# A change to a kernel

A Trainium2 kernel in raw Bass. Each change is traced through the code before it is run; then its result is given, and at the end why.

## The inputs

From the reference program:

~~~python
D_MODEL = 1024
BATCH = 1
SEQ = 256
DEPTH = 1
CHUNK = 64
HEAD_DIM = 64
N_BRANCH = 4
BRANCH_WIDTH = D_MODEL // N_BRANCH
CONV_WIDTH = 3
SC_WIDTH = BRANCH_WIDTH
SB_HEADS = BRANCH_WIDTH // HEAD_DIM
SB_WIDTH = SB_HEADS * HEAD_DIM
SB_BLOCK = 128
RW_HEADS = BRANCH_WIDTH // HEAD_DIM
RW_WIDTH = RW_HEADS * HEAD_DIM
RW_DECAY_LORA = 64
RW_A_LORA = 64
RW_GATE_LORA = 128
RW_GN_EPS = 64e-5
RW_DECAY_SCALE = math.exp(-0.5)
SG_GROUPS = 4
SG_WIDTH = BRANCH_WIDTH
SG_GROUP_WIDTH = SG_WIDTH // SG_GROUPS
SG_CHUNK = 128
D_FF = ((8 * D_MODEL // 3 + 127) // 128) * 128
RMS_EPS = 1e-6
LN_EPS = 1e-5
SC_OFF = 0
SB_OFF = SC_OFF + 3 * SC_WIDTH
RW_OFF = SB_OFF + 3 * SB_WIDTH
RW_COLS = 3 * RW_WIDTH + RW_DECAY_LORA + RW_A_LORA + RW_GATE_LORA
SG_OFF = RW_OFF + RW_COLS
GATE_OFF = SG_OFF + 2 * SG_WIDTH
IN_COLS = GATE_OFF + N_BRANCH * D_MODEL
N_META = 16
NORM_EPS = 1e-6
SSM_WIDTH = D_MODEL // 2
SSM_GROUP = 16
SSM_GROUPS = SSM_WIDTH // SSM_GROUP
SSM_STATE = 64
def setup_inputs(seed=0):
    out = dict(first_inputs(seed))
    for name, value in second_inputs(seed + 1).items():
        if name != "x":
            out[name + "_2"] = value
    return out
def setup_inputs(seed=0):
    import zlib
    import numpy as np
    out = dict(_drawn_inputs(seed))
    spreads = {}
    factors = {'rw_w2': 2.784,
     'rw_a0': 4.538,
     'rw_k_k': 29.028,
     'rw_k_a': 4.3,
     'rw_gn_g': 4.486,
     'rw_gn_b': 8.0,
     'sg_ln_g': 8.0,
     'sg_ln_b': 46.047,
     'sg_b': 4.116,
     'ssm_a_re_2': 64.0,
     'ssm_a_im_2': 41.152,
     'ssm_log_dt_2': 42.104,
     'ssm_b_re_2': 50.36,
     'ssm_b_im_2': 51.648,
     'ssm_c_re_2': 50.368,
     'ssm_c_im_2': 51.184,
     'ssm_w_glu_2': 9.986,
     'ssm_b_glu_2': 64.0,
     'ml_conv_b_2': 3.068,
     'ml_norm_g_2': 4.722,
     'norm2_g_2': 13.486,
     'final_norm_g_2': 7.885,
     'ml_skip_2': 3.424}
    for name, (base, spread) in spreads.items():
        noise = np.random.default_rng([zlib.crc32(name.encode()), seed]).standard_normal(out[name].shape)
        drawn = base * np.exp(spread * noise) if base else spread * noise
        out[name] = jnp.asarray(drawn.astype(out[name].dtype))
    for name, factor in factors.items():
        out[name] = (out[name] * factor).astype(out[name].dtype)
    return out
~~~

## The kernel

This version passes the check below. Parts that the changes do not touch are left out, as marked.

~~~python
from contextlib import ExitStack
import concourse.bass as bass
from concourse import mybir
P = 128
T = 256
M = 16
TT = T + M
D = 1024
KT = D // P
FT = 2816 // P
EARLY = 8
ARENA_PARTS = (0, 5888, 17152, 25344, (P + EARLY) * T)
SLOTS = 8
# ... lines 14 to 59 left out
class Own:
    def __init__(self, eng, steps):
        self.eng, self.steps, self.n = eng, steps, 0
    def link(self, ins):
        self.n += 1
        ins.then_inc(self.steps, 1)
        self.eng.wait_ge(self.steps, self.n)
# ... lines 67 to 69 left out
def build(nc, out, stream, x_t, meta_t, cols, first, second, last, keep):
    with ExitStack() as ctx:
# ... lines 72 to 97 left out
        psum = ctx.enter_context(nc.psum_tensor("psum", [P, 8 * 512], F32))
        bank = [psum[:, i * 512:(i + 1) * 512] for i in range(8)]
# ... lines 100 to 104 left out
        used = [S(f"slot_used{s}") for s in range(SLOTS)]
        drained = [S(f"bank_free{b}") for b in range(8)]
        fill = Ring()
        vec, sca, poo = Own(nc.vector, S("vector_step")), Own(nc.scalar, S("scalar_step")), Own(nc.gpsimd, S("pool_step"))
        def load(sp, slots, rounds=1):
            n, base = len(slots), fill.block
            def one(i):
                for q, s in enumerate(slots):
                    sp.wait_ge(used[s], fill.rounds[s] + i) if fill.rounds[s] else None
# ... lines 114 to 138 left out
        def project(pe, slots, banks, rounds, mats):
            def one(i):
                for q, s in enumerate(slots):
                    b, per, before = use_of(banks, q, len(slots))
                    pe.wait_ge(full[s], (i + pe_at.rounds[s] + 1) * 16)
                    pe.wait_ge(drained[b], i * per + pe_at.banks[b] + before + 1)
                    mats(q, ring[:, s, :].rearrange("p (k n) -> p k n", n=P), bank[b], i).then_inc(used[s], 1)
# ... lines 146 to 151 left out
        def evacuate(eng, slots, banks, rounds, take):
            def one(i):
                for q, s in enumerate(slots):
                    b, _, _ = use_of(banks, q, len(slots))
                    eng.wait_ge(used[s], i + ev_at.rounds[s] + 1)
# ... lines 157 to 190 left out
        def rms_norm(src, dst, gain, eps, squares, width=T, beside=None):
            n = normed["n"]
            before = normed["squares"]
# ... lines 194 to 196 left out
            with nc.Block() as block:
                @block.scalar
                def _(act):
                    for k in range(4):
                        nc.scalar.activation(squares[:, k, 0:width], src(k), ACT.Square).then_inc(sca.steps, 1)
# ... lines 202 to 208 left out
                def _(pe):
                    for k in range(4):
                        pe.wait_ge(sq, before + k + 1)
# ... lines 212 to 215 left out
                def _(dve):
# ... lines 217 to 219 left out
                    for k in range(4):
                        dve.wait_ge(sca.steps, sca.n - 3 + k)
# ... lines 222 to 344 left out
        with nc.Block() as block:
# ... lines 346 to 361 left out
            def _(pe):
# ... lines 363 to 365 left out
                def blocks(n):
# ... lines 367 to 377 left out
                    ins.then_inc(used[s], 1)
                def values(pair, tt):
# ... lines 380 to 387 left out
                    if tt:
                        ins.then_inc(used[s + 1], 1)
# ... lines 390 to 456 left out
            def _(dve):
# ... lines 458 to 460 left out
                v.memset(y[:, 0:2, :], 0.0).then_inc(vec.steps, 1)
# ... lines 462 to 469 left out
                def scaled(n):
                    dve.wait_ge(used[n % 8], n // 8 + 1)
# ... lines 472 to 808 left out
            def _(act):
# ... lines 810 to 830 left out
                for k in range(4):
                    for half in (0, 4):
                        nc.scalar.activation(squares[:, k + half, 0:T], x[:, k + half, :], ACT.Square).then_inc(sca.steps, 1)
# ... lines 834 to 852 left out
                def value_reads(pair, dst):
                    s = 5 + 2 * pair
                    act.wait_ge(used[s], 3)
                    for tt in range(2):
                        a.activation(dst[:, tt, :], bank[pair][:, tt * T:(tt + 1) * T], ACT.Identity,
                                     scale=token_scale_1[:, tt:tt + 1]).then_inc(drained[pair] if tt else used[s - 1], 1)
# ... lines 859 to 885 left out
                act.wait_ge(used[6], 3)
# ... lines 887 to 950 left out
        before = {s: pe_at.rounds[s] + 2 for s in range(SLOTS)}
# ... lines 952 to 954 left out
        def ff_block(n, i=0):
            if n < 0:
                return FF_FIRST[n + 4], before[FF_FIRST[n + 4]] + 1, block_base + n + 5
            if isinstance(i, int) and i == pairs:
                s = FF_LAST[n]
                return s, before[s] + 1, block_base + 4 + 6 * pairs + n + 1
            s = FF_SLOTS[n]
            return s, i + (before[s] + (s in FF_FIRST) + 1), i * 6 + (block_base + 4 + n + 1)
# ... lines 963 to 966 left out
        def ff_low(dve, n, i=0):
            s, filled, number = ff_block(n, i)
            dve.wait_ge(S("high"), number + split["apart"])
            nc.vector.tensor_tensor(low[:, s, :], ring[:, s, :], high[:, s, :].bitcast(F32), ALU.subtract)\
                .then_inc(S("low"), 1)
        x_summed, meta_scaled = S("am_a"), S("gn_root")
        last_slot, last_filled, _ = ff_block(1, pairs)
        xn_filled = [before[s] + (s in FF_FIRST) + pairs * (s in FF_SLOTS) + (s in FF_LAST) + 1 for s in range(4)]
        def xn_part_high(act, n):
            part_high(act, xn_block, n % 4, n // 4 + xn_filled[n % 4])
        with nc.Block() as block:
# ... lines 978 to 984 left out
            def _(pe):
# ... lines 986 to 992 left out
                def onto(m, ks):
# ... lines 994 to 1004 left out
                    if ks[-1] == KT - 1:
                        ins.then_inc(used[s], 1)
# ... lines 1007 to 1043 left out
                    act.wait_ge(drained[b], ev_at.banks[b] + k // 4 + 4)
                    nc.scalar.activation(h_high[:, k, :], x[:, k, :], ACT.Identity, scale=col("ffn_norm_g", k))\
                        .then_inc(S("h_rounded"), 1)
                    nc.scalar.activation(squares[:, k, 0:T], x[:, k, :], ACT.Square).then_inc(S("scalar_step"), 1)
                    if k in (5, 6):
                        ff_high(act, k - 9)
                sca.n += KT
                ff_high(act, -2)
            @block.gpsimd
            def _(pool):
                for k in range(4):
                    pool.wait_ge(S("scalar_step"), sca.n - 3 + k)
                    nc.gpsimd.tensor_tensor(squares[:, 4 + k, 0:T], squares[:, 4 + k, 0:T], squares[:, k, 0:T], ALU.add)\
                        .then_inc(S("norm_squares"), 1)
            @block.vector
            def _(dve):
                v = nc.vector
                def merge_one(n, q, b):
                    dve.wait_ge(S("gate_open"), n + 1)
                    vec.link(v.tensor_tensor(prod[:, 0:2, :], b[:, :].rearrange("p (c t) -> p c t", c=2),
                                             by_branch[:, 0:2, n, :], ALU.mult))
                    return v.tensor_tensor(prod[:, 2:4, :], b3(4 + q), by_branch[:, 2:4, n, :], ALU.mult)
                def merged_lower(k):
                    dve.wait_ge(merged_rounded, k + 2)
                    v.tensor_tensor(merged_low[:, k, :], merged[:, k, :], merged_high[:, k, :].bitcast(F32),
                                    ALU.subtract).then_inc(S("merged"), 1)
                def weights_low(m):
                    part_low(dve, v, o_high, W_O[m], o_base + m + 1)
                for half, slots in enumerate((range(4, 8), range(4))):
                    for q, s in enumerate(slots):
                        k = 4 * half + q
                        evacuate(dve, [s], [q], 1, lambda _, b, i: merge_one(k, q, b))
                        if k:
                            merged_lower(k - 1)
                        dve.wait_ge(drained[q], ev_at.banks[q] + 1)
                        vec.link(v.tensor_tensor(prod[:, 0:2, :], prod[:, 0:2, :], prod[:, 2:4, :], ALU.add))
                        vec.tell(v.tensor_tensor(merged[:, k, :], prod[:, 0, :], prod[:, 1, :], ALU.add), merged_sum, k + 2)
                        if k in (4, 6):
                            weights_low(k // 2 - 2)
                merged_lower(KT - 1)
                def x_low(k):
                    dve.wait_ge(S("h_rounded"), split["h"] + k + 1)
                    v.scalar_tensor_tensor(h_low[:, k, :], x[:, k, :], col("ffn_norm_g", k), h_high[:, k, :].bitcast(F32),
                                           ALU.mult, ALU.subtract).then_inc(S("h_parts"), 1)
                for k, s in enumerate(W_O):
                    if k + 2 < KT:
                        weights_low(k + 2)
                    evacuate(dve, [s], [k % 4], 1, lambda _, b, i: v.tensor_tensor(
# ... lines 1092 to 1098 stand in the diff
            split["blocks"] += 8
            assert block_base == split["blocks"] and all(before[s] == pe_at.rounds[s] for s in before)
            @block.sync
            def _(sp):
                sp.dma_start(meta, meta_t).then_inc(S("meta_in"), 16)
                load(sp, FF_SLOTS, pairs)
                load(sp, FF_LAST)
                load(sp, range(4))
                sp.wait_ge(S("meta_in"), 32)
            @block.tensor
            def _(pe):
                mm = nc.tensor.matmul
                def up(n, i=0):
                    j = n // 3 % 2 if n >= 0 else n // 2 % 2
                    if n >= 0:
                        pe.wait_ge(up_taken, i * 4 + (2 * j + 2))
                    for part in range(2):
                        s, _, number = ff_block(n + part, i)
                        b = bank[4 + 2 * j + part][:, 0:T]
                        pe.wait_ge(S("low"), number)
                        if n + part == -1:
                            pe.wait_ge(S("norm_mean"), n_norm + 1)
                        for k in range(KT):
                            w = slice(k * P, (k + 1) * P)
                            if n == -4 and part == 0:
                                pe.wait_ge(S("h_parts"), h_base + k + 1)
                            mm(b, high[:, s, w], h_high[:, k, :], start=k == 0, stop=False)
                            mm(b, high[:, s, w], h_low[:, k, :], start=False, stop=False)
                            ins = mm(b, low[:, s, w], h_high[:, k, :], start=False, stop=k == KT - 1)
                        ins.then_inc(used[s], 1)
                        if n == -4 and part == 0:
                            for k in range(4):
                                pe.wait_ge(S("norm_squares"), normed["squares"] + k + 1)
                                ins = mm(bank[7][:, 0:T], ones, squares[:, 4 + k, 0:T], start=k == 0, stop=k == 3)
                            ins.then_inc(S("norm_total"), 1)
                def down(n, i, j, last_one=False, first=False):
                    s, _, number = ff_block(n, i)
                    pe.wait_ge(S("low"), number)
                    pe.wait_ge(S("ff_hidden"), i * 2 + (j + 3))
                    for c in range(KT):
                        b, w = bank[c // 2][:, c % 2 * T:(c % 2 + 1) * T], slice(c * P, (c + 1) * P)
                        mm(b, high[:, s, w], hid_high[:, j, :], start=first and c % 2 == 0, stop=False)
                        mm(b, high[:, s, w], hid_low[:, j, :], start=False, stop=False)
                        ins = mm(b, low[:, s, w], hid_high[:, j, :], start=False, stop=last_one and c % 2 == 1)
                        if last_one and c in (1, 3, 5):
                            ins.then_inc(x_summed, 1)
                    ins.then_inc(used[s], 1)
                up(-4)
# ... lines 1147 to 1164 left out
            def _(dve):
# ... lines 1166 to 1168 left out
                def scale_up(i, j):
                    for part in range(2):
                        s = FF_SLOTS[3 * j + part]
                        dve.wait_ge(used[s], i + (before[s] + 1))
# ... lines 1173 to 1192 left out
                ff_low(dve, -1)
                dve.wait_ge(S("norm_root"), n_norm + 1)
                with dve.Fori(0, pairs) as i:
                    for j in range(2):
                        scale_up(i, j)
                        convolve(i, j)
                        for part in range(3):
                            ff_low(dve, 3 * j + part, i)
                scale_up(pairs, 0)
                convolve(pairs, 0)
                ff_low(dve, 0, pairs)
                scale_up(pairs, 1)
                convolve(pairs, 1)
                ff_low(dve, 1, pairs)
                gain_1, gain_2 = (par[:, at[n]:at[n] + KT] for n in ("final_norm_g", "norm1_g_2"))
                dve.wait_ge(S("meta_in"), 32)
                v.tensor_tensor(both_g, gain_1, gain_2, ALU.mult)
                v.tensor_tensor(meta_g, meta, gain_2.unsqueeze(2).broadcast_to([P, KT, M]), ALU.mult)\
                    .then_inc(meta_scaled, 1)
                v.tensor_tensor(meta_squares, meta, meta, ALU.mult)
                vec.link(v.tensor_tensor(both_square, gain_1, gain_1, ALU.mult))
                vec.link(v.tensor_scalar(both_square, both_square, RMS_EPS, None, ALU.add))
                for n in range(2):
                    part_low(dve, nc.vector, xn_block, n, split["blocks"] + 3 * FT + n + 1)
                v.tensor_copy(sums_of[:, :, 0:64], both_square.unsqueeze(2).broadcast_to([P, KT, 64]))
                v.tensor_copy(sums_of[:, :, 64:P], ones[:, 0:64].unsqueeze(1).broadcast_to([P, KT, 64]))
                v.memset(eps_row[0:64, :], RMS_EPS * RMS_EPS)
                v.memset(eps_row[64:P, :], RMS_EPS)
            @block.scalar
            def _(act):
                def silu(i, j):
                    act.wait_ge(S("up_read"), i * 2 + (j + 1))
                    nc.scalar.activation(conv[:, j, 0, :], conv[:, j, 0, :], ACT.Silu).then_inc(S("ff_silu"), 1)
                ff_high(act, -1)
                nc.scalar.activation(spare[:], ones[:, 0:1], ACT.Sqrt)
                act.wait_ge(S("norm_mean"), n_norm + 1)
                nc.scalar.activation(scale[:, 0:T], scale[:, 0:T], ACT.Sqrt).then_inc(S("norm_root"), 1)
                with act.Fori(0, pairs) as i:
                    for j in range(2):
                        ff_high(act, 3 * j, i)
                        silu(i, j)
                        ff_high(act, 3 * j + 1, i)
                        ff_high(act, 3 * j + 2, i)
                for j in range(2):
                    ff_high(act, j, pairs)
                    silu(pairs, j)
                for n in range(AHEAD):
                    xn_part_high(act, n)
            @block.gpsimd
            def _(pool):
                p = nc.gpsimd
                pool.sem_inc(S("ff_hidden"), 2)
# ... lines 1245 to 1253 stand in the diff
                                    ones.unsqueeze(1).broadcast_to([P, 2, P]), ALU.mult).then_inc(S("hid_step"), 1)
                    pool.wait_ge(S("hid_step"), i * 4 + (2 * j + 2))
                    p.tensor_tensor(hid_low[:, j, :], hid, hid_high[:, j, :].bitcast(F32), ALU.subtract)\
                        .then_inc(S("ff_hidden"), 1)
                with pool.Fori(0, pairs) as i:
                    hide(i, 0)
                    hide(i, 1)
                hide(pairs, 0)
                hide(pairs, 1)
            split["blocks"] += 3 * FT
            split["h"] += KT
            normed["squares"] += 4
            for tiles in (pe_at, ev_at):
                tiles.advance(FF_FIRST, 1, None)
                tiles.advance(FF_SLOTS, pairs, None)
                tiles.advance(FF_LAST, 1, None)
                for b in range(4):
                    tiles.banks[b] += 1
            n_norm = normed["n"]
            normed["n"] += 1
            a7 = Area(arena, a6.at)
            xm, us = a7.take(8, TT), a7.take(4, TT)
            zg = a7.take(24, T)
            s_at, s_size = offsets(SECOND)
            snd = a7.take(s_size)
            def g2(name, lo=0, n=None):
                return snd[:, s_at[name] + lo:s_at[name] + lo + (n or SECOND[name])]
            CT, OT = TT // 2, T // 2
            PAIRS = 8
            r1 = Area(arena)
            rows = r1.take(6, TT)
            small = r1.take(20, 16)
            colb = r1.take(3, 4)
            dmat = [r1.take(640), r1.take(640)]
            hg, hsq = r1.take(2, T), r1.take(2, T)
            den, h_sums, h_root, expc = r1.take(2, 1), r1.take(2, 1), r1.take(2, 1), r1.take(2, 4)
            ramp = r1.take(CT)
            k0 = r1.take(4, P)
            x_squares = Area(arena, 18560).take(8, T)
            P_BANKS = (4, 5, 6, 0, 1, 2, 3, 4, 5, 6, 0, 1)
            both = arena[:, a6.at:a6.at + 12 * TT].rearrange("p (c t) -> p c t", t=TT)
            assert r1.at <= 4992
            a8 = Area(arena, a7.at)
            er, ei = a8.take(16, CT), a8.take(16, CT)
            xc = a8.take(8, TT)
            assert a8.at <= 25344
            ca = a8.take(2, 512)
            ab = a8.take(2, 512)
# ... lines 1302 to 1309 left out
            qc, h_ml = xm, xm[:, :, M:TT]
# ... lines 1311 to 1357 left out
            def _(sp):
                sp.wait_ge(used[last_slot], last_filled)
# ... lines 1360 to 1394 left out
            def _(dve):
                v = nc.vector
                def step(ins):
                    vec.n += 1
                    ins.then_inc(vec.steps, 1)
                    return vec.n
# ... lines 1401 to 1416 left out
                for b in range(4):
                    if b < 3:
                        dve.wait_ge(x_summed, ONCE + b + 1)
                    else:
                        dve.wait_ge(used[last_slot], last_filled)
# ... lines 1422 to 1510 left out
                dve.wait_ge(used[3], projected)
# ... lines 1512 to 1531 left out
                vec.link(v.tensor_scalar(lf, lf, 0.0, None, ALU.min))
                vec.link(v.tensor_tensor(lf, lf, absf, ALU.subtract))
                one_row = ones[0:4, 0:1].broadcast_to([4, TT])
                vec.link(v.tensor_tensor_scan(cf, one_row, lf, 0.0, ALU.mult, ALU.add))
                vec.link(v.tensor_tensor_scan(mx, lf, ig, 0.0, ALU.add, ALU.max))
                vec.link(v.tensor_tensor(ig, ig, cf, ALU.subtract))
                vec.tell(v.tensor_tensor(cf, cf, mx, ALU.subtract), S("ml_rows"))
                dve.wait_ge(a_rows, ONCE + 1)
                dve.wait_ge(bt_read, ONCE + 1)
                are_b, aim_b = (bank[6 + n][:, :].rearrange("p (c n) -> p c n", c=4) for n in range(2))
                t2, t3 = (zt[:, n].rearrange("p a t -> p (a t)")[:, 0:512].rearrange("p (c n) -> p c n", c=4) for n in range(2))
                t0, t1 = (d[:, 0:512].rearrange("p (c n) -> p c n", c=4) for d in dmat)
                dve.wait_ge(k0_made, ONCE + 1)
                v.tensor_tensor(t0, are_b, b_re, ALU.mult)
                v.tensor_tensor(t1, aim_b, b_im, ALU.mult)
                v.tensor_tensor(t2, are_b, b_im, ALU.mult)
                vec.link(v.tensor_tensor(t3, aim_b, b_re, ALU.mult))
                v.tensor_tensor(ab_re, t0, t1, ALU.subtract)
                vec.tell(v.tensor_tensor(ab_im, t2, t3, ALU.add), ab_ready, ONCE + 1)
                dve.wait_ge(S("ml_cols"), 1)
                vec.tell(v.tensor_copy(colb, bank[5][:, 0:12].rearrange("p (s h) -> p s h", s=3)), S("ml_cols_read"))
                dve.wait_ge(S("ml_cols"), 2)
                vec.tell(v.tensor_copy(expc, bank[5][:, 16:24].rearrange("p (a h) -> p a h", a=2)), S("ml_cols_read"), 2)
                def rotate(p):
                    dve.wait_ge(S("bu_done"), p + 1)
                    cs, sn = er[:, 2 * p:2 * p + 2, :], ei[:, 2 * p:2 * p + 2, :]
                    xr, xi = (rot[:, n, :].rearrange("p (s t) -> p s t", s=2) for n in range(2))
                    q0, q1 = (rt[:, n, :].rearrange("p (s t) -> p s t", s=2) for n in range(2))
                    v.tensor_tensor(q0, bu_im, sn, ALU.mult)
                    real = step(v.tensor_tensor(xr, bu_re, cs, ALU.mult))
                    v.tensor_tensor(q1, bu_re, sn, ALU.mult)
                    v.tensor_tensor(xi, bu_im, cs, ALU.mult).then_inc(S("bu_turned"), 1)
                    dve.wait_ge(vec.steps, real)
                    step(v.tensor_tensor(xr, xr, q0, ALU.add))
                    dve.wait_ge(S("bu_turned"), p + 1)
                    vec.link(v.tensor_tensor(xi, xi, q1, ALU.subtract))
                def scan(p):
                    if p >= 2:
                        dve.wait_ge(S("s_ready"), p - 1)
                    for s in range(2):
                        r = sm(S_R2)[:, 2 * p + s:2 * p + s + 1].broadcast_to([P, CT])
                        for c in range(2):
                            xx = rot[:, c, s * CT:(s + 1) * CT]
                            ins = v.tensor_tensor_scan(zt[:, p % 2, 2 * c + s, :], r, xx, 0.0, ALU.mult, ALU.add)
                    vec.link(ins)
                    vec.tell(v.tensor_tensor(s_tmp[p % 2][:, 1], zt[:, p % 2, 2:4, CT - OT - 1:CT],
                                             er[:, 2 * p:2 * p + 2, CT - OT - 1:CT], ALU.mult), S("z_ready"), p + 1)
                def finish_y(c):
# ... lines 1580 to 1594 stand in the diff
                    d1, d2, dm = d[:, 0:T], d[:, T:T + P], d[0:M, 384:640]
                    dve.wait_ge(S("head_scores"), hh + 1)
                    v.scalar_tensor_tensor(d1, bank[2][:, 0:T], colb[:, 1, hh:hh + 1], g2("neg0"), ALU.add, ALU.add)
                    v.scalar_tensor_tensor(d2, bank[2][:, P:T], colb[:, 2, hh:hh + 1], g2("neg1", P, P), ALU.add, ALU.add)
# ... lines 1599 to 1610 stand in the diff
                        dve.wait_ge(S("z_sigmoid"), 1)
                    vec.tell(v.tensor_tensor(hg, by_token[:, :, 0:T], zsig[:, :, hh * T:(hh + 1) * T], ALU.mult),
                             head_gated, ONCE + hh + 1)
                    vec.link(v.tensor_scalar(den, by_token[:, :, T:T + 1], -1.0, None, ALU.mult))
# ... lines 1615 to 1628 stand in the diff
                a = nc.scalar
                qn = {"n": 0}
                def read_unit(dst, src):
                    act.wait_ge(S("qkv_done"), qn["n"] + 1)
                    a.activation(dst, src, ACT.Copy).then_inc(S("qkv_read"), 1)
                    qn["n"] += 1
                def silu(c):
                    act.wait_ge(S("ml_conv"), c + 1)
                    a.activation(xc[:, c, :], xc[:, c, :], ACT.Silu).then_inc(S("xc_ready"), 1)
                act.wait_ge(meta_scaled, ONCE + 1)
                a.activation(xn_high[:, :, 0:M], meta_g, ACT.Copy)
                for k in range(KT):
                    act.wait_ge(drained[k // 2], free_at[k // 2])
                    ins = a.activation(xn_high[:, k, M:TT], x[:, k, :], ACT.Identity, scale=both_g[:, k:k + 1])
                    if k % 2:
                        ins.then_inc(S("h_rounded"), 1)
                xn_part_high(act, 3)
                for b in range(4):
                    ins = a.activation(x_squares[:, 2 * b:2 * b + 2, :], x[:, 2 * b:2 * b + 2, :], ACT.Square)
                    if b % 2:
                        ins.then_inc(S("norm_squares"), 1)
                xn_part_high(act, 4)
                a.activation(spare[:], ones[:, 0:1], ACT.Sqrt)
                act.wait_ge(S("norm_mean"), n_norm + 1)
                a.activation(roots[:], roots[:], ACT.Sqrt).then_inc(S("norm_root"), 1)
                xn_part_high(act, 5)
                act.wait_ge(scale_spread, ONCE + 1)
                sca.tell(a.activation(scale[:, 0:TT], bank[7][:, 0:TT], ACT.Copy), scales_made, ONCE + 1)
                ldt = par[:, at["ssm_log_dt_2"]:at["ssm_log_dt_2"] + 16]
                sca.tell(a.activation(sm(S_DT), ldt, ACT.Exp), S("s5_dt"))
                for n in range(6, 12):
                    xn_part_high(act, n)
                silu(0)
                for k in range(8):
                    read_unit(vc[:, k, :], bank[2 + qn["n"] % 4][:, 0:TT])
                silu(1)
                silu(2)
                z_reads(act, 1)
                silu(3)
                for st in range(3):
                    for half in range(2):
                        n = M if st == 0 else P
                        read_unit(vt[0:n, st, 2 * half:2 * half + 2, 0:T],
                                  bank[2 + qn["n"] % 4][0:n, :].rearrange("p (h e) -> p h e", h=2))
                for c in range(4, 8):
                    silu(c)
                z_reads(act, 1)
                act.wait_ge(S("s5_angle"), 1)
# ... lines 1677 to 1702 left out
                act.wait_ge(poo.steps, k0_zeroed)
# ... lines 1704 to 1741 left out
            def _(pe):
# ... lines 1743 to 1827 left out
                for w in range(3):
                    pe.sem_inc(used[4 + w], 1)
# ... lines 1830 to 1895 left out
                for hh in range(4):
# ... lines 1897 to 1912 left out
                    if hh == 0:
                        pe.wait_ge(S("ml_cols_read"), 2)
                        pe.wait_ge(poo.steps, k0_zeroed)
# ... lines 1916 to 1963 left out
            def _(pe):
# ... lines 1965 to 1992 left out
                def onto(q, ks):
# ... lines 1994 to 1998 left out
                    if ks[-1] == KT - 1:
                        ins.then_inc(used[s], 1)
# ... lines 2001 to 2011 left out
            def _(act):
# ... lines 2013 to 2017 left out
                nc.scalar.activation(ml_high, h_ml, ACT.Copy).then_inc(S("h_rounded"), 1)
# ... lines 2019 to 2043 left out
            def _(dve):
                v = nc.vector
                dve.wait_ge(S("h_rounded"), split["h"] + 1)
                v.tensor_tensor(ml_low, h_ml, ml_high.bitcast(F32), ALU.subtract).then_inc(S("h_parts"), 1)
# ... lines 2048 to 2126 left out
            acts_in = [S(name) for name in ("gh_done", "gh_read")]
# ... lines 2128 to 2138 left out
            def eights(eng, count, one):
                if count >= 8:
                    with eng.Fori(0, count // 8) as i:
                        for q in range(8):
                            one(q, i)
                for q in range(count % 8):
                    one(q, count // 8)
# ... lines 2146 to 2159 left out
            def _(sp):
# ... lines 2161 to 2167 left out
                def fetch(q, i):
                    s = ring_slot(q)
                    sp.wait_ge(used[s], uses(q, i) - 1)
# ... lines 2171 to 2176 left out
                def acts_back(half, group):
                    src = kept[bass.ds(group, 1)].rearrange("a p q t -> (a p) (q t)")
                    dst = early[:, 4 * half:4 * half + 4, :].rearrange("p q t -> p (q t)")
                    sp.dma_start(dst, src).then_inc(acts_in[half], 16)
# ... lines 2181 to 2196 left out
                with sp.Fori(0, 15) as i:
                    for q in range(8):
                        if q == 0:
                            sp.wait_ge(S("gated"), i * 8 + 1)
                            acts_back(0, i * 2 + 1)
                        if q == 4:
                            sp.wait_ge(S("gated"), i * 8 + 4)
                            acts_back(1, i * 2 + 2)
                        fetch(q + 136, i)
                sp.wait_ge(S("gated"), 121)
                acts_back(0, 31)
            @block.tensor
            def _(pe):
# ... lines 2210 to 2264 left out
                for s in (1, 2):
                    pe.sem_inc(used[s], 1)
# ... lines 2267 to 2270 left out
                def whole(q, i):
# ... lines 2272 to 2278 left out
                    ins.then_inc(used[s], 1)
                def by_halves(q, i):
                    m, s, b = q - WHOLE, ring_slot(q), bank[U_BANKS[q % 2]]
                    pe.wait_ge(S("act_made"), i * 8 + (q + 1))
                    for k in range(KT):
                        if k % 4 == 0:
                            pe.wait_ge(S("half_low"), i * 16 + (2 * m + k // 4 + 1))
# ... lines 2286 to 2290 left out
                    ins.then_inc(used[s], 1)
# ... lines 2292 to 2302 left out
                eights(pe, WHOLE, whole)
# ... lines 2304 to 2311 left out
                eights(pe, QUADS, block_and_rows)
                eights(pe, PLAIN, lambda q, i: by_halves(q + WHOLE + 1 + QUADS, i))
                def values(q, i, last_one=False):
                    m, s = q + P - WHOLE, ring_slot(q + P)
                    pe.wait_ge(S("gated"), i * 8 + (q + 1))
                    for half, w in enumerate(halves):
                        pe.wait_ge(S("half_low"), i * 16 + (2 * m + half + 1))
# ... lines 2319 to 2327 left out
                    if not last_one:
                        ins.then_inc(used[s], 1)
                eights(pe, P - 1, values)
                values(7, P // 8 - 1, True)
            @block.scalar
            def _(act):
# ... lines 2334 to 2341 left out
                def half_high(q, i):
# ... lines 2343 to 2347 left out
                    if m >= 2:
                        act.wait_ge(used[ring_slot(q - 2)], uses(q - 2, i))
                    nc.scalar.activation(expert_high[:, m % 2, halves[1]], ring[:, s, halves[1]], ACT.Copy)\
                        .then_inc(S("half_high"), 1)
                def gelu(q, i):
                    act.wait_ge(used[ring_slot(q)], uses(q, i))
# ... lines 2354 to 2413 left out
                eights(act, QUADS, ahead_and_gates)
                eights(act, P - 2 - WHOLE - QUADS, ahead)
# ... lines 2416 to 2419 left out
                eights(act, P - 2, value_high)
            @block.gpsimd
            def _(pool):
                for m, s in enumerate(QS[AHEAD:]):
                    part_low(pool, nc.gpsimd, q_high, s, q_base + AHEAD + m + 1)
                eights(pool, WHOLE, lambda q, i: part_low(pool, nc.gpsimd, q_high, ring_slot(q),
                                                          i * 8 + (q_base + 16 + q + 1)))
            @block.vector
            def _(dve):
                v = nc.vector
                def step(ins):
                    vec.n += 1
                    ins.then_inc(vec.steps, 1)
                    return vec.n
                def top16(rows, width):
                    found = [step(v.max(val[:, 0:8], src)) for val, ind, src in rows]
                    for r, (val, ind, src) in enumerate(rows):
                        dve.wait_ge(vec.steps, found[r])
                        step(v.max_index(ind[:, 0:8], val[:, 0:8], src))
                        found[r] = step(v.match_replace(work[:, r, 0:width], val[:, 0:8], src, -3e38))
                    for r, (val, ind, src) in enumerate(rows):
                        dve.wait_ge(vec.steps, found[r])
                        found[r] = step(v.max(val[:, 8:16], work[:, r, 0:width]))
                    for r, (val, ind, src) in enumerate(rows):
                        dve.wait_ge(vec.steps, found[r])
                        last_one = step(v.max_index(ind[:, 8:16], val[:, 8:16], work[:, r, 0:width]))
                    dve.wait_ge(vec.steps, last_one)
# ... lines 2447 to 2497 left out
                        dst = b_f if j == 0 else shift_f[:, j, :]
                        ins = v.scalar_tensor_tensor(dst, a_f, -scale_a, flat_f, ALU.mult, ALU.add)
                    vec.link(ins)
                    for j in (1, 2, 3):
                        vec.link(v.scalar_tensor_tensor(b_f, shift_f[:, j, :], -lines[j][0] * lines[j][1], b_f,
                                                        ALU.add, ALU.max))
                    for s in range(2):
                        vec.link(v.tensor_tensor(hot[2 * tt + s], which_f[:, s, :].unsqueeze(2).broadcast_to([P, P, 16]),
                                                 iota[:, 0:16].unsqueeze(1).broadcast_to([P, P, 16]), ALU.is_equal))
                    for s in range(2):
                        ins = hot_times_keys(v, tt, s)
                    vec.link(ins)
                    for s in range(2):
                        vec.link(v.tensor_reduce(picked[:, tt, s, :], hot[2 * tt + s], AX, ALU.add))
                def pick(tt):
                    dve.wait_ge(S("soft_exp"), tt + 1)
                    vec.link(v.tensor_reduce(sums[:, 0, :], tops[tt], AX, ALU.add))
                    vec.link(v.reciprocal(sums[:, 1, :], sums[:, 0, :]))
                    vec.tell(v.tensor_tensor(picked[:, tt, 2, :].rearrange("p (h k) -> p h k", h=8), tops[tt],
                                             sums[:, 1, :].unsqueeze(2).broadcast_to([P, 8, 16]), ALU.mult),
                             S("picked"), tt + 1)
                candidates(0)
                candidates(1)
                pick(0)
                pick(1)
                def half_low(q, i):
                    m, s = q - WHOLE, ring_slot(q)
                    for half, w in enumerate(halves):
                        dve.wait_ge(S("half_high"), i * 16 + (2 * m + half + 1))
                        v.tensor_tensor(low[:, s, w], ring[:, s, w], expert_high[:, m % 2, w].bitcast(F32), ALU.subtract)\
                            .then_inc(S("half_low"), 1)
                half_low(WHOLE, 0)
                half_low(WHOLE + 1, 0)
                dve.wait_ge(S("chosen_t"), 1)
                for tt in range(2):
                    ins = v.tensor_copy(chosen[:, :, tt * P:(tt + 1) * P],
                                        bank[ROW_BANKS[tt]][:, 0:3 * P].rearrange("p (n t) -> p n t", n=3))
                vec.link(ins)
                dve.wait_ge(S("x_taken"), 1)
                def rows(q, i):
                    b, t = hots[q % 2], i * 32 + 4 * q
                    dve.wait_ge(S("rows_free"), i * 8 + (q + 1))
                    v.tensor_tensor(b[:, 1], iota.unsqueeze(1).broadcast_to([P, 4, P]),
                                    chosen[:, 1, bass.ds(t, 4)].unsqueeze(2).broadcast_to([P, 4, P]), ALU.is_equal)
                    for n in range(4):
                        ins = v.tensor_scalar(b[:, 0, n, :], iota, chosen[:, 0, bass.ds(t + n, 1)],
                                              chosen[:, 2, bass.ds(t + n, 1)], ALU.is_equal, ALU.mult)
                    ins.then_inc(S("rows_ready"), 1)
# ... lines 2546 to 2565 stand in the diff
            last_g = a_end.take(D)
            last_in, last_product, last_scaled = S("meta_in"), S("sb_out"), S("early_read")
            ORDER = (0, 2, 1, 3)
            assert a_end.at <= 32 * T
            @block.scalar
            def _(act):
                nc.scalar.activation(spare[:], ones[:, 0:1], ACT.Sqrt)
                for n, b in enumerate(ORDER):
                    act.wait_ge(rows_summed, ONCE + n + 1)
                    nc.scalar.activation(square[:, b, :], bank[b][:, :], ACT.Square,
                                         accum_out=stat[:, b // 2, b % 2:b % 2 + 1]).then_inc(S("norm_squares"), 1)
                act.wait_ge(S("last_mean"), 2)
                nc.scalar.activation(stat[:, :, 3:4], stat[:, :, 2:3], ACT.Sqrt).then_inc(S("last_root"), 1)
                act.wait_ge(last_product, ONCE + 3)
                act.wait_ge(S("last_root"), 2)
                for b in (0, 1):
                    nc.scalar.activation(result[:, b, :], prod[:, b, :], ACT.Copy, scale=stat[:, 0, 3:4])\
                        .then_inc(S("result"), 1)
            @block.vector
            def _(dve):
                v = nc.vector
                def product(n):
                    b = ORDER[n]
                    c = b % 2 * 512
                    dve.wait_ge(S("norm_squares"), squares_base + n + 1)
                    v.tensor_tensor(prod[:, b, :], bank[b][:, :], last_g[:, c:c + 512], ALU.mult).then_inc(last_product, 1)
                dve.wait_ge(last_in, 48)
                for n in range(3):
                    product(n)
                dve.wait_ge(S("norm_squares"), squares_base + 4)
                vec.link(v.tensor_tensor(stat[:, :, 2:3], stat[:, :, 0:1], stat[:, :, 1:2], ALU.add))
                vec.link(v.tensor_scalar(stat[:, :, 2:3], stat[:, :, 2:3], 1.0 / D, RMS_EPS, ALU.mult, ALU.add))
                vec.tell(v.reciprocal(stat[:, :, 2:3], stat[:, :, 2:3]), S("last_mean"), 2)
                product(3)
                dve.wait_ge(S("last_root"), 2)
                dve.wait_ge(last_product, ONCE + 4)
                for b in (3, 2):
                    v.tensor_scalar(result[:, b, :], prod[:, b, :], stat[:, 1, 3:4], None, ALU.mult).then_inc(last_scaled, 1)
            @block.sync
            def _(sp):
                sp.dma_start(last_g, last).then_inc(last_in, 16)
                for sem, at_n, b in ((S("result"), 1, 0), (last_scaled, ONCE + 1, 3), (last_scaled, ONCE + 2, 2), (S("result"), 2, 1)):
                    c = b % 2 * 512
                    sp.wait_ge(sem, at_n)
                    sp.dma_start(out[b // 2 * P:(b // 2 + 1) * P, c:c + 512], result[:, b, :]).then_inc(S("written"), 16)
                sp.wait_ge(S("written"), 80)
def _blocks(w):
    k, n = w.shape
# ... lines 2614 to 2730 left out
~~~

## The check

Each version is built for the chip and then run in the instruction-level simulator with its race detector on. The run must end, and the outputs must be finite and agree with the reference within bounds. A version can fail by a data race, a semaphore race, a deadlock, NaN or inf, wrong values, a read of memory that it has not written, or a refusal by the build. The simulator fills memory that was never written with NaN and refuses most reads of bytes that still belong to an earlier tile.

## Change 1, to the kernel above

~~~diff
--- before.py
+++ after.py
@@ -1092,7 +1092,8 @@
                         x[:, k, :], x[:, k, :], b[:, 0:T], ALU.add))
                     if k:
                         x_low(k - 1)
-                ff_low(dve, -4)
+                    if k == KT - 2:
+                        ff_low(dve, -4)
                 x_low(KT - 1)
                 ff_low(dve, -3)
                 ff_low(dve, -2)
@@ -1245,9 +1246,9 @@
                 def hide(i, j):
                     pool.wait_ge(S("ff_silu"), i * 2 + (j + 1))
                     s = FF_SLOTS[3 * j + 2]
-                    pool.wait_ge(used[s], i + before[s])
                     hid = hidden[:, j, :]
                     p.tensor_tensor(hid, conv[:, j, 0, :], conv[:, j, 1, :], ALU.mult).then_inc(S("hid_step"), 1)
+                    pool.wait_ge(used[s], i + before[s])
                     pool.wait_ge(S("hid_step"), i * 4 + (2 * j + 1))
                     p.tensor_tensor(hid_high[:, j, :].rearrange("p (a t) -> p a t", a=2),
                                     hid.rearrange("p (a t) -> p a t", a=2),
@@ -1580,15 +1581,17 @@
                     dve.wait_ge(S("c_done"), 2 * c + 2)
                     vec.tell(v.scalar_tensor_tensor(us[:, c, M:TT], us[:, c, M:TT], col("ssm_d_2", c), y_bank,
                                                     ALU.mult, ALU.add), y_taken, ONCE + c + 1)
-                def finish_head(hh):
+                def read_head(hh):
                     dve.wait_ge(S("ml_sums"), hh + 1)
                     for c in (2 * hh, 2 * hh + 1):
-                        done = step(v.tensor_scalar(h_ml[:, c, :], bank[4][:, c % 2 * T:(c % 2 + 1) * T],
+                        read_at[c] = step(v.tensor_scalar(h_ml[:, c, :], bank[4][:, c % 2 * T:(c % 2 + 1) * T],
                                                     col("ml_norm_g_2", c), None, ALU.mult))
+                def skip_head(hh):
                     for c in (2 * hh, 2 * hh + 1):
-                        dve.wait_ge(vec.steps, done - 1 + c % 2)
+                        dve.wait_ge(vec.steps, read_at[c])
                         v.scalar_tensor_tensor(h_ml[:, c, :], xc[:, c, M:TT], col("ml_skip_2", c), h_ml[:, c, :],
                                                ALU.mult, ALU.add)
+                read_at = {}
                 dve.wait_ge(S("tables"), 1)
                 for hh in range(4):
                     d = dmat[hh % 2]
@@ -1599,12 +1602,14 @@
                     vec.tell(v.tensor_scalar(dm, bank[2][0:M, 0:T], colb[0:M, 0, hh:hh + 1], None, ALU.add),
                              S("head_logs"), hh + 1)
                     if hh:
-                        finish_head(hh - 1)
+                        read_head(hh - 1)
                     dve.wait_ge(S("head_exp"), hh + 1)
                     vec.link(v.scalar_tensor_tensor(d[:, 0:384], bank[3][:, 0:384], 0.0625, d[:, 0:384], ALU.mult, ALU.mult))
                     vec.tell(v.scalar_tensor_tensor(dm, bank[2][0:M, T:2 * T], 0.0625, dm, ALU.mult, ALU.mult),
                              S("head_weights"), hh + 1)
                     rotate(2 * hh)
+                    if hh:
+                        skip_head(hh - 1)
                     scan(2 * hh)
                     dve.wait_ge(S("head_sums"), hh + 1)
                     if hh == 0:
@@ -1615,14 +1620,15 @@
                     vec.link(v.tensor_tensor(den, den, by_token[:, :, T:T + 1], ALU.max))
                     vec.link(v.tensor_tensor(den, den, expc[:, :, hh:hh + 1], ALU.max))
                     vec.link(v.scalar_tensor_tensor(den, den, RMS_EPS, den, ALU.mult, ALU.mult))
+                    if hh:
+                        finish_y(hh - 1)
                     rotate(2 * hh + 1)
                     dve.wait_ge(squares_summed, ONCE + hh + 1)
                     vec.link(v.scalar_tensor_tensor(h_root, h_sums, 1.0 / T, den, ALU.mult, ALU.add))
                     vec.tell(v.reciprocal(h_root, h_root), S("ml_inverse"), hh + 1)
                     scan(2 * hh + 1)
-                    if hh:
-                        finish_y(hh - 1)
-                finish_head(3)
+                read_head(3)
+                skip_head(3)
                 finish_y(3)
             @block.scalar
             def _(act):
@@ -2546,20 +2552,23 @@
                 def low_and_rows(q, i):
                     half_low(q + WHOLE + 2, i)
                     rows(q + 1, i)
-                def gated(q, i):
+                def gated(q, i, value_low=True):
                     j = i * 8 + q
                     e = early[:, 4 * ((q // 4 + 1) % 2) + q % 4, :]
                     g = G[:, j, :] if isinstance(j, int) else G[:, bass.ds(j, 1), :].rearrange("p a t -> p (a t)")
-                    dve.wait_ge(acts_in[(q // 4 + 1) % 2], i * 16 + (ONCE + 16))
+                    dve.wait_ge(acts_in[(q // 4 + 1) % 2], i * 16 + (ONCE + 16 * (q // 8 + 1)))
                     v.tensor_tensor(e, e, g, ALU.mult).then_inc(act_gated, 1)
-                    half_low(q + P, i)
+                    if value_low:
+                        half_low(q + P, i)
                     dve.wait_ge(gate_rounded, i * 8 + (ONCE + q + 1))
                     v.tensor_tensor(gate_low[:, q % 4, :], e, gate_high[:, q % 4, :].bitcast(F32), ALU.subtract)\
                         .then_inc(S("gated"), 1)
                 rows(0, 0)
                 eights(dve, QUADS - 1, low_and_rows)
                 eights(dve, P - WHOLE - QUADS - 1, lambda q, i: half_low(q + WHOLE + QUADS + 1, i))
-                eights(dve, P, gated)
+                half_low(P, 0)
+                gated(0, 0, value_low=False)
+                eights(dve, P - 1, lambda q, i: gated(q + 1, i))
             squares_base = normed["squares"] + 1
             a_end = Area(arena)
             square, prod, result, stat = a_end.take(4, 512), a_end.take(4, 512), a_end.take(4, 512), a_end.take(2, 4)
~~~

### Trace

1. The hunks in order.
- Output-projection loop: `ff_low(dve, -4)` moves from after the loop into trip `k == KT - 2` = 6. It touches ring, `high` and `low` of slot FF_FIRST[0], and semaphores "high" and "low".
- Pool `hide`: `wait_ge(used[s], i + before[s])` moves below the product that writes `hid`.
- `finish_head` splits into `read_head` (bank 4 to `h_ml`) and `skip_head` (adds `xc`); `read_at` holds the step numbers.
- Head loop: `skip_head(hh-1)` goes after `rotate(2*hh)`, and `finish_y(hh-1)` moves ahead of `rotate(2*hh+1)`.
- `gated`: gains `value_low` and the term `16 * (q // 8 + 1)`. `half_low(P, 0)` and trip 0 are peeled, and 127 trips follow with q+1.

2. `ff_low(-4)`: could it wait for something behind it? Its number is block_base + 1. The scalar engine issues `ff_high(act, k - 9)` at k = 5 for block -4. Before that it needs the drains of x[0..5], and DVE at k = 6 has already evacuated 0 to 6. That scalar work needs neither x[6] nor x[7]. `ff_high` also needs the slot refilled, hence the PE's last W_O use of that slot. The latest PE bank reuse is m = 7 on bank 3, which DVE drained at k = 3. The last `weights_low(k + 2)` is issued at k = 5, before the moved call, so the PE can finish every W_O block without DVE going further. No cycle.

3. Does the move disturb counts on "low" or overwrite live bytes? `weights_low(7)` is issued at k = 5 and `ff_low(-4)` at k = 6, so that order stands, and -3 and -2 still follow. The slot's old `low` was read by W_O matmuls. The refill waits `used[s]`, which the last matmul increments, and "high" follows the refill. `x_low` increments another semaphore, "h_parts".

4. `hide`: what did the moved wait protect? The PE reads `hid_high` and `hid_low` in `down`, and both are still written after the wait. `hid` itself is read only by the two later Pool instructions. Question: can `hid(i+1, 0)` overwrite bytes that `hid_low(i, 0)` still reads? Between them stands `hide(i, 1)`, with `wait_ge(hid_step, i*4 + 4)` on the high part of (i, 1), issued after `hid_low(i, 0)`. The Trainium skill's GPSIMD page says each core starts instruction N+1 once it finishes its share of N, and completion needs all eight cores. So that increment means the earlier read is over. For j = 1, `hide(i+1, 0)` waits `(i+1)*4 + 2` likewise. Trips 0, a middle i and `pairs` have the same shape, as the tail calls follow in order.

5. First trip: the product still waits `ff_silu` ≥ 1, so `conv` is ready. The moved wait at i = 0 is before[s], already reached by W_O's use of the slot. The product now comes no later than before, so nothing can wait longer on "hid_step".

6. `read_head(hh-1)`: it stands where `finish_head` stood, after "ml_sums" ≥ hh and before `head_weights`. The following `vec.link` on d waits for the step count, so bank 4 has been read before `head_weights` hh+1 is announced, as before. The number of steps is unchanged, two per head. The PE's wait for bank 4 is in left-out lines.

7. `skip_head(hh-1)`: for hh = 1, c = 0, 1; `read_at[0]`, `read_at[1]` were set in the same trip. The old waits were done-1 and done, the same numbers. After the loop, `read_head(3)` sets 6 and 7 before `skip_head(3)`. `read_at = {}` is bound before any call. Does `rotate` touch `h_ml` or `xc`? It names `rot`, `rt`, `er`, `ei` and the bu banks; `er`, `ei` and `xc` are separate takes of `a8`, and `h_ml` lies in `xm`. The skip result is needed by `nc.scalar.activation(ml_high, h_ml, ...)` in a later block. No printed line rewrites `xc` meanwhile.

8. `finish_y(hh-1)`: waits c_done ≥ 2*hh, for pairs 0 to 2*hh-1. For hh = 1 it needs pairs 0 and 1; `scan(1)` ended the previous trip and announced `z_ready` 2. For hh = 3 it needs pairs up to 5; `scan(5)` is done and z_ready is at 7 through `scan(6)`. So the DVE inputs are all ahead. Could the PE put C(2*hh-1) behind a wait for `ml_inverse` hh+1 or for `bu_turned` 2*hh+2? Those now follow `finish_y`, and that would be a cycle. The PE order is in left-out lines; nothing printed shows such placement. This stays an open risk.

9. Data of `finish_y`: it writes `us[:, hh-1, M:TT]` after both C products of that chunk, and `y_taken` still rises ONCE+1 to ONCE+4 in order. Freeing `y_bank` earlier can only release the PE sooner. The operands are unchanged, with one PSUM input.

10. `gated` numbers. Peeled: q = 0, i = 0, j = 0, an int; e = early[4], acts_in[1] ≥ ONCE+16, gate_rounded ≥ ONCE+1. `eights(P - 1)` gives 15 loop trips of q+1 = 1..8 and a tail of 1..7 at i = 15. At q = 8: e index 4*((2+1)%2)+0 = 4; acts_in[1] ≥ i*16+ONCE+32, the old value for (0, i+1); gate_rounded i*8+ONCE+9 also equals the old. `bass.ds(j, 1)` peaks at 14*8+8 = 120, and the tail ends at 127. `gate_low` index 8%4 = 0 matches.

11. `half_low(136, i)`: threshold i*16 + 2*(136-WHOLE) + half + 1, equal to the old (128, i+1) with 16 more. m%2 is unchanged by 8. `ring_slot(136)` is already used by `fetch(q + 136, i)`, and rings repeat per 8 blocks or the old loop would fail. The final count is still 128 value blocks, as (128, 0) was peeled.

12. Refills: `acts_back(1, ...)` fires at gated ≥ i*8+4 and feeds q+1 = 8 of the same trip; DVE has passed q+1 = 3 by then. `acts_back(0, ...)` at i*8+1 feeds 4..7 and follows the last read of early[0:4] at 8i-1. No cycle.

13. Order change: `half_low(P, 0)` now precedes the first `act_gated`. Would the scalar engine round gate 0 before `half_high(P)`? If so it deadlocks. `ahead` runs P-2-WHOLE-QUADS trips, leaving two expert blocks; the lines around value block P are left out. `half_high` for P waits `used` of P-2, and DVE has supplied `half_low` through P-1 (last index WHOLE+QUADS+1 + P-WHOLE-QUADS-2 = P-1). Nothing printed ties it to the gate.

14. Weighing: every printed count and hazard closes. The riskiest new access is `hid` written ahead of the `used` wait, closed by the Pool's waits on "hid_step". The remaining risk is a deadlock from unprinted queue order, at `finish_y` or at `half_low(P, 0)`. The forecast is that the version passes.

Verdict before the run: it passes the check (chance of passing: 77 in 100).

### Result

The version passed the check.

## Why change 1 passed

A near version failed with a data race:

~~~text
PsumBankConflict: PSUM bank conflict (core 0): DVE READ(psum) and the earlier PE WRITE(psum) both use PSUM bank 4, partitions 0-31, and nothing orders them: the earlier instruction is PE instruction #4353 and engine DVE is only synchronized with PE instructions through #4344.
Prior Instruction I-6630 :  PE Matmult wait:S[head_weights]>=2 out=[dt.float32@psum_set+2048:[[4096, 128], [1, 257]]] in=[dt.float32@arena_set+31745:[[38912, 16], [1, 257]], dt.float32@arena_set+2988:[[38912, 16], [1, 128]]] start_tensor_calc=True stop_tensor_calc=False tile_size=(32, 128) tile_position=(0, 0) 
[cut]
~~~

From that version to this one:

~~~diff
--- before.py
+++ after.py
@@ -1582,13 +1582,15 @@
                     vec.tell(v.scalar_tensor_tensor(us[:, c, M:TT], us[:, c, M:TT], col("ssm_d_2", c), y_bank,
                                                     ALU.mult, ALU.add), y_taken, ONCE + c + 1)
-                def finish_head(hh):
+                def read_head(hh):
                     dve.wait_ge(S("ml_sums"), hh + 1)
                     for c in (2 * hh, 2 * hh + 1):
-                        done = step(v.tensor_scalar(h_ml[:, c, :], bank[4][:, c % 2 * T:(c % 2 + 1) * T],
+                        read_at[c] = step(v.tensor_scalar(h_ml[:, c, :], bank[4][:, c % 2 * T:(c % 2 + 1) * T],
                                                     col("ml_norm_g_2", c), None, ALU.mult))
+                def skip_head(hh):
                     for c in (2 * hh, 2 * hh + 1):
-                        dve.wait_ge(vec.steps, done - 1 + c % 2)
+                        dve.wait_ge(vec.steps, read_at[c])
                         v.scalar_tensor_tensor(h_ml[:, c, :], xc[:, c, M:TT], col("ml_skip_2", c), h_ml[:, c, :],
                                                ALU.mult, ALU.add)
+                read_at = {}
                 dve.wait_ge(S("tables"), 1)
                 for hh in range(4):
@@ -1600,4 +1602,6 @@
                     vec.tell(v.tensor_scalar(dm, bank[2][0:M, 0:T], colb[0:M, 0, hh:hh + 1], None, ALU.add),
                              S("head_logs"), hh + 1)
+                    if hh:
+                        read_head(hh - 1)
                     dve.wait_ge(S("head_exp"), hh + 1)
                     vec.link(v.scalar_tensor_tensor(d[:, 0:384], bank[3][:, 0:384], 0.0625, d[:, 0:384], ALU.mult, ALU.mult))
@@ -1606,5 +1610,5 @@
                     rotate(2 * hh)
                     if hh:
-                        finish_head(hh - 1)
+                        skip_head(hh - 1)
                     scan(2 * hh)
                     dve.wait_ge(S("head_sums"), hh + 1)
@@ -1624,5 +1628,6 @@
                     vec.tell(v.reciprocal(h_root, h_root), S("ml_inverse"), hh + 1)
                     scan(2 * hh + 1)
-                finish_head(3)
+                read_head(3)
+                skip_head(3)
                 finish_y(3)
             @block.scalar
~~~

The place where this could most easily break is bank 4 in the head loop. `read_head(hh - 1)` reads head hh-1's output there, and the next head's PE matmuls write the same bank once `head_weights` reaches hh+1.

The order is kept in the code. `read_head(hh - 1)` precedes the `vec.link` on `d[:, 0:384]`. Its reads go through `step`, which raises `vec.n`, so that link waits for them before the `vec.tell` of `S("head_weights"), hh + 1` is issued. `finish_head` stood in the same place in the kernel before the change.

The near version called `finish_head(hh - 1)` after `rotate(2 * hh)`, behind the announcement. Its message names a PE write `wait:S[head_weights]>=2` at `psum_set+2048`, which is 4 * 512, bank 4. The width of 257 is T+1, matching `by_token`. At hh = 1 the unordered DVE READ is very likely head 0's `tensor_scalar` from `bank[4]`; the DVE instruction is not printed.

Only `skip_head` stays after `rotate`, and it touches `h_ml` and `xc`, no PSUM. The bank 4 order comes from code and message. The Trainium skill's PSUM page adds that two engines in one bank and quadrant at once raise an error, and colliding reads mostly return wrong data.

On a chip. No chip run of this version is shown, and a pass in the simulator leaves that open.

The trace in hindsight. The forecast was right. Step 6 decided it: `read_head` comes before `head_weights` hh+1 and the link on `d` makes the reads complete first. Step 6 left the PE's wait for bank 4 to unprinted lines; the near version's message supplies it, `S[head_weights]>=2` for head 1. Step 8 (PE order around `finish_y`) and step 13 (scalar order around `half_low(P, 0)`) rested on left-out lines and were left as open deadlock risks; the simulator pass shows that neither occurs there. The recounts hold: 15 trips plus 7, threshold i*16+ONCE+32 at q = 8, a `bass.ds` peak of 120. The closing step ranked `hid` as the riskiest access, while the near run points to bank 4.

To carry over. When PSUM reads are moved in a loop whose next matmuls reuse the bank, check that they complete before the semaphore increment that releases those matmuls; here only the part working on SBUF moved behind it.
